# A change to a kernel

A Trainium2 kernel in Tile for eight cores. Each change is traced through the code before it is run; then its result is given, and at the end why.

## The inputs

From the reference program:

~~~python
D_MODEL = 1024
BATCH = 1
SEQ = 1024
DEPTH = 1
D_PLE = 256
RWKV_WIDTH = D_MODEL // 2
HEAD_SIZE = 64
N_HEADS = RWKV_WIDTH // HEAD_SIZE
POOL_WIDTH = D_MODEL - RWKV_WIDTH
POOL_WINDOWS = (2, 4, 8, 16)
N_POOL_GROUPS = len(POOL_WINDOWS)
POOL_GROUP = POOL_WIDTH // N_POOL_GROUPS
DECAY_LORA = 64
AAA_LORA = 64
GATE_LORA = 128
RWKV_SPLITS = (RWKV_WIDTH, 2 * RWKV_WIDTH, 3 * RWKV_WIDTH, 3 * RWKV_WIDTH + DECAY_LORA, 3 * RWKV_WIDTH + DECAY_LORA + AAA_LORA)
RWKV_IN = 3 * RWKV_WIDTH + DECAY_LORA + AAA_LORA + GATE_LORA
IN_WIDTH = RWKV_IN + POOL_WIDTH
D_FF = -(-8 * D_MODEL // (3 * 256)) * 256
ALPHA = (2.0 * DEPTH) ** 0.25
BETA = (8.0 * DEPTH) ** -0.25
LN_EPS = 1e-5
GN_EPS = 1e-5 * HEAD_SIZE
kernel_name = 'hybrid_rwkv7_pool_deepnorm'
~~~

The reference program's inputs, by name, type and shape, before any split over the cores:

~~~text
x: bfloat16 [1, 1024, 1024]
p: bfloat16 [1, 1, 1024, 256]
ln_in_g: bfloat16 [1024]
ln_in_b: bfloat16 [1024]
w_in: bfloat16 [1, 1024, 2304]
mu_shift: bfloat16 [1, 1792]
w0: bfloat16 [1, 512]
wl_up: bfloat16 [1, 64, 512]
a0: bfloat16 [1, 512]
al_up: bfloat16 [1, 64, 512]
gl_up: bfloat16 [1, 128, 512]
k_k: bfloat16 [1, 512]
k_a: bfloat16 [1, 512]
r_k: bfloat16 [1, 8, 64]
lnx_g: bfloat16 [1, 512]
lnx_b: bfloat16 [1, 512]
pool_w: bfloat16 [1, 4, 128, 128]
pool_scale: bfloat16 [1, 512]
w_out: bfloat16 [1, 1024, 1024]
ln1_g: bfloat16 [1, 1024]
ln1_b: bfloat16 [1, 1024]
ffn_gate: bfloat16 [1, 1024, 2816]
ffn_up: bfloat16 [1, 1024, 2816]
ffn_down: bfloat16 [1, 2816, 1024]
pl_proj: bfloat16 [1, 256, 1024]
pl_gate: bfloat16 [1, 1024, 1024]
ln2_g: bfloat16 [1, 1024]
ln2_b: bfloat16 [1, 1024]
~~~

## The kernel

This version passes the check below. Parts that the changes do not touch are left out, as marked.

~~~python
import ml_dtypes
import numpy as np
import concourse.bass as bass
from concourse import mybir
from concourse.kernels.custom_comms.mesh import tile_mesh_alltoall_device
from concourse.libnrt import PhysicalAddress, get_dma_mask_from_physical, logical_to_physical_core_id
from contextlib import ExitStack
AF = mybir.ActivationFunctionType
OP = mybir.AluOpType
BF = mybir.dt.bfloat16
F32 = mybir.dt.float32
ALL = ("core_a", "core_b", "hbm")
GROUPS = [list(range(8))]
CDEC = float(np.exp(-0.5))
ALPHA = float(2.0 ** 0.25)
LN_EPS = 1e-5
GN_EPS = 1e-5 * 64
NFF = 22
LEVELS = (2, 4, 8, 16, 32)
WIDE = ("ident", "rst", "up_s", "up_i", "cen", "ones")
HALF = ("id64", "us64", "u1", "l2", "l4", "l8", "l16", "l32")
KO = (0, 4, 1, 5, 2, 6, 3, 7)
# ... lines 23 to 43 left out
    def upper(b):
        return ((s // (2 * b)) == (t // (2 * b))) & ((t // b) % 2 == 1) & ((s // b) % 2 == 0)
# ... lines 46 to 71 left out
def kernel(tc, ins, outs):
    nc = tc.nc
    out = outs[0]
    V, A, G, PE, SP = nc.vector, nc.scalar, nc.gpsimd, nc.tensor, nc.sync
# ... lines 76 to 79 left out
    NT = tab.shape[1]
# ... lines 81 to 84 left out
    def cm(h, j):
        return (j // 2) * 4 + h * 2 + (j % 2)
    with ExitStack() as top:
# ... lines 88 to 92 left out
        masks = cp.tile([128, NT], BF, name="masks")
        wz = cp.tile([128, 512], BF, name="wz")
        V.memset(wz[:], 0.5)
        def warm(n, t):
            for _ in range(n):
                PE.matmul(t, lhsT=wz[:, 0:128], rhs=wz[:, 0:t.shape[-1]], start=True, stop=True)
        def mk(n):
            if n in WIDE:
                o = WIDE.index(n) * 128
                return masks[:, o:o + 128]
            o = len(WIDE) * 128 + HALF.index(n) * 64
            return masks[:, o:o + 64]
        ident = mk("ident")
        A.preload_act_table_set("natural_log_exp_and_others")
        xo = f1.tile([128, 1024], BF, name="xo")
        SP.dma_start(out=xo[:, 0:512], in_=ins["x"][0, :, 0:512])
        A.dma_start(out=xo[:, 512:1024], in_=ins["x"][0, :, 512:1024])
        vrA = f1.tile([18, 128], BF, name="vrA")
        A.dma_start(out=vrA[0:8, :], in_=ins["ln_in_g"].rearrange("(k p) -> k p", p=128))
        SP.dma_start(out=vrA[8:16, :], in_=ins["ln_in_b"].rearrange("(k p) -> k p", p=128))
        G.dma_start(out=masks[:, 0:256], in_=tab_d[:, 0:256])
        G.dma_start(out=masks[:, 256:NT], in_=tab_d[:, 256:NT])
        A.dma_start(out=vrA[16:18, :], in_=ins["mu_shift"][0, 1536:1792].rearrange("(j c) -> j c", j=2))
        wsl = f1.tile([128, 8, 448], BF, name="wsl")
# ... lines 117 to 121 left out
        mub = f1.tile([128, 1, 64], BF, name="mub")
        for i_, o_ in ((0, 512),):
            SP.dma_start(out=mub[:, i_, :], in_=ins["mu_shift"][0:1, bass.ds(pid * 64 + o_, 64)].to_broadcast([128, 64]))
        wsh = f1.tile([128, 1, 8, 64], BF, name="wsh")
        vrB = f1.tile([10, 128], BF, name="vrB")
        vrC = fa.tile([20, 128], BF, name="vrC")
        def dup(r, n):
            return vrB[r:r + n, :].rearrange("j (h c) -> j h c", h=2)
        wal = cp.tile([128, 64], BF, name="wal")
        G.dma_start(out=wal[0:64, :], in_=ins["wl_up"][0])
        G.dma_start(out=wal[64:128, :], in_=ins["al_up"][0])
        for r, nm in ((2, "w0"), (3, "a0"), (4, "k_k")):
            G.dma_start(out=dup(r, 1), in_=ins[nm][0:1, :].unsqueeze(1).to_broadcast([1, 2, 64]))
        G.dma_start(out=dup(5, 1), in_=ins["k_a"][0:1, :].unsqueeze(1).to_broadcast([1, 2, 64]))
        G.dma_start(out=dup(6, 1), in_=ins["r_k"][0, 0:1, :].unsqueeze(1).to_broadcast([1, 2, 64]))
# ... lines 137 to 142 left out
        glt = cp.tile([128, 64], BF, name="glt")
        lgx = cp.tile([128, 64], BF, name="lgx")
        lbx = cp.tile([128, 64], BF, name="lbx")
        bandt = cp.tile([128, 4, 128], BF, name="bandt")
        edget = cp.tile([128, 2, 4, 16], BF, name="edget")
        vecA = cp.tile([128, 18], F32, name="vecA")
        derl = cp.tile([128, 2], F32, name="derl")
        vec = cp.tile([128, 30], F32, name="vec")
        der = cp.tile([128, 16], F32, name="der")
        ybT = cp.tile([128, 4, 128], BF, name="ybT")
        ycat = cp.tile([128, 8, 64], BF, name="ycat")
        ysend = cp.tile([128, 8, 64], BF, name="ysend")
        pin = cp.tile([128, 256], BF, name="pin")
        plp = cp.tile([128, 2, 1024], BF, name="plp")
        hTo = cp.tile([128, 8, 130], BF, name="hTo")
        G.memset(hTo[:, :, 0:2], 0.0)
        hTa = cp.tile([128, 8, 128], BF, name="hTa")
        zs = cp.tile([128, 3, 2, 256], BF, name="zs")
        lgg = cp.tile([128, 8, 64], BF, name="lgg")
        bvg = cp.tile([128, 8, 64], BF, name="bvg")
        epsg = cp.tile([128, 1], F32, name="epsg")
        V.memset(epsg[:], GN_EPS)
        epsl = cp.tile([128, 1], F32, name="epsl")
        V.memset(epsl[:], LN_EPS)
        ln15 = cp.tile([128, 1], F32, name="ln15")
        V.memset(ln15[:], 15.0 * float(np.log(2.0)))
        rst = fa.tile([128, 4, 128], BF, name="rst")
        G.tensor_copy(out=rst[:], in_=mk("rst").unsqueeze(1).to_broadcast([128, 4, 128]))
        def ln_stats(halves, pool, tagp):
            st = pool.tile([128, 2, 6], F32, name=tagp + "st")
            mv = pool.tile([128, 2], F32, name=tagp + "mv")
            rs = pool.tile([128, 1], F32, name=tagp + "rs")
            nb = pool.tile([128, 1], F32, name=tagp + "nb")
            for q in range(2):
                V.bn_stats(out=st[:, q, :], in_=halves[q])
            V.bn_aggr(out=mv[:], in_=st[:])
            A.activation(rs[:], mv[:, 1:2], AF.Ln, bias=epsl[:])
            A.activation(rs[:], rs[:], AF.Exp, scale=-0.5)
            V.scalar_tensor_tensor(out=nb[:], in0=mv[:, 0:1], scalar=-1.0, in1=rs[:], op0=OP.mult, op1=OP.mult)
            return rs, nb
# ... lines 183 to 197 left out
        hTe = [f1.tile([128, 8, 4, 130], BF, name="hTe%d" % i) for i in range(2)]
        lsend = f1.tile([128, 2, 130], BF, name="lsend")
        lg = fa.tile([128, 8, 2, 130], BF, name="lg")
        pm = top.enter_context(tc.psum_pool(name="pm", bufs=1))
        def bank(shape, dt=F32, nm="b"):
            return pm.tile(shape, dt, name=nm, tag="ps", bufs=6)
        def bank2(shape, dt=F32, nm="c"):
            return pm.tile(shape, dt, name=nm, tag="psq", bufs=2)
        UN = {"k": (256, 8), "r": (320, 7), "v": (384, 9)}
        zp = {n: bank([128, 2, 256], F32, "z" + n) for n in UN}
        ACTE, PEE, DVEE = mybir.EngineType.Activation, mybir.EngineType.PE, mybir.EngineType.DVE
        zwarm = zp["v"][:].rearrange("p a b -> p (a b)")
        with tc.manual_schedule(engines={ACTE, PEE, DVEE}):
            rs0, nb0 = ln_stats([xo[:, 0:512], xo[:, 512:1024]], f1, "o")
            warm(8, zwarm)
            vps = bank2([128, 32], BF, "vps")
            PE.transpose(vps[:, 0:18], vrA[:], ident[0:18, 0:18])
            warm(1, zwarm)
            xh = f1.tile([128, 1024], BF, name="xh")
            V.tensor_scalar(out=xh[:, 0:512], in0=xo[:, 0:512], scalar1=rs0[:], scalar2=nb0[:], op0=OP.mult, op1=OP.add)
# ... lines 218 to 225 left out
            t1l = f1.tile([128, 2, 128], F32, name="t1l")
            for j in range(2):
                A.activation(t1l[:, j, :], psl[j][:], AF.Identity, scale=derl[:, j:j + 1])
                V.scalar_tensor_tensor(out=lsend[:, j, 1:128], in0=psl[j][:, 0:127], scalar=vecA[:, 16 + j:17 + j], in1=t1l[:, j, 1:128], op0=OP.mult, op1=OP.add)
                V.tensor_scalar(out=lsend[:, j, 128:130], in0=psl[j][:, 126:128], scalar1=vecA[:, 16 + j:17 + j], scalar2=None, op0=OP.mult)
            A.copy(lsend[:, :, 0], t1l[:, :, 0])
            for i_, n in ((0, "k"),):
                wn = wsl[:, :, UN[n][0]:UN[n][0] + 64]
                V.tensor_tensor(out=wsh[:, i_], in0=wn, in1=mub[:, i_:i_ + 1, :].to_broadcast([128, 8, 64]), op=OP.mult)
                V.tensor_tensor(out=wn, in0=wn, in1=wsh[:, i_], op=OP.subtract)
            V.tensor_scalar(out=hTa[:], in0=hTo[:, :, 2:130], scalar1=ALPHA, scalar2=None, op0=OP.mult)
            A.preload_act_table_set("exp_and_others")
            def vrows(r_, n_, o_):
                vps = bank2([128, 32], BF, "vps2")
                PE.transpose(vps[:, 0:n_], r_[:], ident[0:n_, 0:n_])
                V.tensor_copy(out=vec[:, o_:o_ + n_], in_=vps[:, 0:n_])
            warm(5, zwarm)
            vrows(vrB, 10, 0)
            V.tensor_scalar(out=der[:, 0:10], in0=vec[:, 0:10], scalar1=-1.0, scalar2=1.0, op0=OP.mult, op1=OP.add)
            V.tensor_scalar(out=der[:, 2:4], in0=vec[:, 2:4], scalar1=0.5, scalar2=None, op0=OP.mult)
            V.tensor_scalar(out=der[:, 4:5], in0=vec[:, 5:6], scalar1=0.5, scalar2=None, op0=OP.mult)
            V.tensor_scalar(out=der[:, 5:6], in0=vec[:, 5:6], scalar1=-0.5, scalar2=1.0, op0=OP.mult, op1=OP.add)
            warm(6, zwarm)
        PLE = mybir.EngineType.Pool
        order = ExitStack()
# ... lines 251 to 261 left out
        wout = wp.tile([128, 8, 1024], BF, name="wout", offset=0)
        gate = [wp.tile([128, 8, 1408], BF, name="gate%d" % i, offset=16384 + i * 22528) for i in range(2)]
        up = [wp.tile([128, 8, 1408], BF, name="up0", offset=16384 + 45056)]
        wu = wp.tile([128, 8, 512], BF, name="wu", offset=16384 + 67584)
        seed = hTe[1][0:1, 0, 0, 2:3]
        G.tensor_copy(out=wu[0:1, 0, 0:1], in_=seed)
        hTl = cp.tile([128, 8, 32], BF, name="hTl")
        G.tensor_copy(out=wout[0:1, 0, 0:1], in_=seed)
        G.tensor_copy(out=gate[0][0:1, 0, :].rearrange("p (q c) -> p q c", q=2)[:, :, 0], in_=hTe[1][0:1, 0, 0, 2:4])
        G.tensor_copy(out=up[0][0:1, 0, :].rearrange("p (q c) -> p q c", q=2)[:, :, 0], in_=hTe[1][0:1, 0, 0, 2:4])
        poolw = cp.tile([128, 4, 128], BF, name="poolw")
        G.tensor_copy(out=poolw[0:1, 0, 0:1], in_=seed)
        G.tensor_copy(out=glt[0:1, 0:1], in_=seed)
        G.tensor_copy(out=lgx[0:1, 0:1], in_=seed)
        G.tensor_copy(out=lbx[0:1, 0:1], in_=seed)
        G.tensor_copy(out=bandt[0:1, 0, 0:1], in_=seed)
        G.tensor_copy(out=edget[0:1, 0, 0, 0:1], in_=seed)
        G.tensor_copy(out=pin[0:1, 0:1], in_=seed)
        G.tensor_copy(out=plp[0:1, 0, 0:1], in_=seed)
        G.tensor_copy(out=gate[1][0:1, 0, 0:1], in_=seed)
        SP.dma_start(out=wu[:], in_=winv[:, :, 1792:2304])
        def halo(piece):
            V.tensor_copy(out=hTe[piece][:, 1:8, :, 1], in_=hTe[piece][:, 0:7, :, 129])
        def zmm(n, piece, which=(0, 1), ks=range(4)):
            col = UN[n][0]
            taps = 2 if n == "k" else 1
            for tap in which[:taps]:
                for k in ks:
                    kk_ = piece * 4 + k
                    lt = wsl[:, kk_, col:col + 64] if tap == 0 else wsh[:, 0, kk_, :]
                    for q in range(2):
                        for h in range(2):
                            c0 = q * 4 + h * 2
                            PE.matmul(zp[n][64 * h:64 * h + 64, q, :], lhsT=lt, rhs=hTe[piece][:, c0:c0 + 2, k, 2 - tap:130 - tap], start=(piece == 0 and tap == 0 and k == 0 and q == 0), stop=(piece == 1 and tap == taps - 1 and k == 3 and q == 1))
        E32 = ("thw", "cs", "nrm", "csm")
        def ta(shape, dt, nm):
            if nm in ("sq", "rn", "rk"):
                return fa.tile(shape, dt, name=nm, tag="e16", bufs=2)
            if nm in E32:
                return fa.tile(shape, dt, name=nm, tag="e32", bufs=4)
            return fa.tile(shape, dt, name=nm)
        twd = ta([64, 8, 128], BF, "twd")
        psw = bank([128, 2, 256], F32, "psw")
        psa = bank([128, 2, 256], F32, "psa")
        thw = ta([128, 512], F32, "thw")
        tha = ta([128, 512], BF, "tha")
# ... lines 308 to 322 left out
        ane = ta([128, 512], BF, "ane")
        aq = ta([128, 4, 2, 128], BF, "aq")
        bn = ta([128, 4, 128], BF, "bn")
        k2 = ta([128, 512], BF, "k2")
        kt = ta([128, 4, 128], BF, "kt")
        rk = ta([128, 512], BF, "rk")
        rz = zs[:, 1].rearrange("p a b -> p (a b)")
        vz = zs[:, 2].rearrange("p a b -> p (a b)")
        def c4(t):
            return t[:].rearrange("p (a b) -> p a b", a=4)
        t1s = {}
        t2s = {}
        def shift_a(n):
            vi = UN[n][1]
            ps = zp[n]
            t1s[n] = t1 = fa.tile([128, 2, 256], F32, name="t1", tag="t1", bufs=1)
            t2s[n] = t_ = fa.tile([128, 2, 256], BF, name="t2", tag="t2", bufs=1)
            G.memset(t_[0:64, 0, 0:1], 0.0)
            A.activation(t1[:], ps[:], AF.Identity, scale=der[:, vi:vi + 1])
        def shift_b(n):
            vi = UN[n][1]
            ps, t_ = zp[n], t2s[n]
            A.activation(t_[:, :, 1:256], ps[:, :, 0:255], AF.Identity, scale=vec[:, vi:vi + 1])
            A.activation(t_[64:128, :, 0], ps[0:64, :, 255], AF.Identity, scale=vec[0:64, vi:vi + 1])
            A.activation(t_[0:64, 1, 0:1], ps[64:128, 0, 255:256], AF.Identity, scale=vec[64:128, vi:vi + 1])
        def shift_g(n):
            u = list(UN).index(n)
            G.tensor_tensor(out=zs[:, u], in0=t1s[n][:], in1=t2s[n][:], op=OP.add)
        R2 = (slice(0, 64), slice(64, 128))
        def half(n, k):
            return mk(n).unsqueeze(1).to_broadcast([128, k, 64])
        LTd = ta([128, 8, 64], BF, "LTd")
        LTo = ta([64, 8, 64], BF, "LTo")
        U = fa.tile([128, 8, 64], BF, name="U", tag="U", bufs=2)
        M = fa.tile([128, 8, 64], BF, name="M", tag="M", bufs=2)
        bks = {}
        def bscores(jp):
            bks[jp] = bk = [bank([128, 2, 128]) for _ in range(2)]
            for m in range(2):
                for h in range(2):
                    j = jp * 2 + m
                    hs = R2[h]
                    PE.matmul(bk[h][0:64, m, 0:128], lhsT=bn[hs, j, 0:64], rhs=aq[hs, j, 0, :], start=True, stop=True)
                    PE.matmul(bk[h][64:128, m, 0:64], lhsT=bn[hs, j, 64:128], rhs=aq[hs, j, 0, 64:128], start=True, stop=True)
        def bevac(jp):
            gs = slice(jp * 4, jp * 4 + 4)
            for h in range(2):
                c0 = cm(h, jp * 2)
                V.tensor_tensor(out=LTd[:, c0:c0 + 2, :], in0=bks[jp][h][:, :, 0:64], in1=half("us64", 2), op=OP.mult)
            V.tensor_tensor(out=LTd[:, gs, :], in0=LTd[:, gs, :], in1=half("id64", 4), op=OP.add)
            V.tensor_tensor(out=U[:, gs, :], in0=LTd[:, gs, :], in1=half("u1", 4), op=OP.mult)
            ps = bank2([128, 4, 64])
            for i in range(4):
                for r in R2:
                    PE.matmul(ps[r, i, :], lhsT=U[r, jp * 4 + i, :], rhs=mk("id64")[r, :], start=True, stop=True)
            A.copy(M[:, gs, :], ps[:])
        uT = cp.tile([128, 2, 512], BF, name="uT")
        ups = {}
        def umm(ks):
            if 0 in ks:
                ups[0] = bank2([128, 512], F32, "ups")
            for k in ks:
                PE.matmul(ups[0][:], lhsT=hTo[:, k, 2:130], rhs=wu[:, k, :], start=(k == 0), stop=(k == 7))
        def uhalo():
            ups[1] = bank([128, 512], F32, "uph")
            for a in range(2):
                for j in range(4):
                    PE.matmul(ups[1][32 * j:32 * j + 32, :], lhsT=hTl[:, 2 * j + a, :], rhs=wu[:, 2 * j + a, :], start=(a == 0), stop=(a == 1), tile_position=(0, 32 * j))
        with tc.manual_schedule(engines={ACTE, PEE, DVEE}):
            halo(0)
# ... lines 393 to 395 left out
            for q in range(2):
                for h in range(2):
                    c0 = q * 4 + h * 2
                    PE.matmul(psa[64 * h:64 * h + 64, q, :], lhsT=wal[64:128, :], rhs=lg[64:128, c0:c0 + 2, 0, 0:128], start=True, stop=True)
            zmm("r", 0, (0,), (0, 1))
            for q in range(2):
                for h in range(2):
                    c0 = q * 4 + h * 2
                    PE.matmul(psw[64 * h:64 * h + 64, q, :], lhsT=wal[0:64, :], rhs=twd[:, c0:c0 + 2, :], start=True, stop=True)
            zmm("r", 0, (0,), (2, 3))
            A.activation(tha[:], psa[:].rearrange("p a b -> p (a b)"), AF.Tanh, bias=der[:, 3:4], scale=0.5)
# ... lines 407 to 409 left out
            V.tensor_scalar(out=ane[:], in0=tha[:], scalar1=-0.5, scalar2=-0.5, op0=OP.mult, op1=OP.add)
            V.tensor_scalar(out=k2[:], in0=tha[:], scalar1=der[:, 4:5], scalar2=der[:, 5:6], op0=OP.mult, op1=OP.add)
            halo(1)
            zmm("k", 1)
# ... lines 414 to 422 left out
            kz = zp["k"][:].rearrange("p a b -> p (a b)")
            A.activation(kk[:], kz, AF.Identity, scale=vec[:, 4:5])
            V.tensor_tensor(out=sq[:], in0=kk[:], in1=kk[:], op=OP.mult)
            V.tensor_tensor(out=k2[:], in0=k2[:], in1=kz, op=OP.mult)
            psn = bank2([128, 512], F32, "psn")
            PE.matmul(psn[:], lhsT=mk("ones"), rhs=sq[:], start=True, stop=True)
            zmm("v", 0, ks=(2, 3))
            zmm("v", 1)
# ... lines 431 to 435 left out
            A.activation(eqx[:, :, 1:129], csm[:], AF.Exp, scale=-CDEC)
            shift_a("r")
            QS = (slice(0, 256), slice(256, 512))
            for qs in QS:
                V.tensor_scalar(out=nrm[:, qs], in0=psn[:, qs], scalar1=1e-24, scalar2=None, op0=OP.max)
            for qs in QS:
                A.activation(nrm[:, qs], nrm[:, qs], AF.Ln, scale=float(2.0 ** 30))
                A.activation(rn[:, qs], nrm[:, qs], AF.Exp, bias=ln15[:], scale=-0.5)
            V.tensor_tensor(out=c4(ane), in0=c4(ane), in1=ek[:], op=OP.mult)
            for q in range(2):
                qs = QS[q]
                js = slice(q * 2, q * 2 + 2)
                V.tensor_tensor(out=kkn[:, qs], in0=kk[:, qs], in1=rn[:, qs], op=OP.mult)
                V.tensor_tensor(out=aq[:, js, 0, :], in0=c4(kkn)[:, js], in1=eqx[:, js, 0:128], op=OP.mult)
                V.tensor_tensor(out=bn[:, js], in0=c4(kkn)[:, js], in1=c4(ane)[:, js], op=OP.mult)
            A.activation(f64[:], e64[:], AF.Exp, scale=-CDEC)
            bscores(0)
            umm(range(2))
            bscores(1)
            for h in range(2):
                A.copy(ff[64 * h:64 * h + 64, :].rearrange("p (q m) -> p q m", q=2), f64[:].rearrange("p (q h m) -> p q h m", q=2, h=2)[:, :, h, :])
            umm(range(2, 4))
            shift_b("r")
            bevac(0)
            umm(range(4, 6))
            bevac(1)
            for jp in range(2):
                for h in range(2):
                    c0 = cm(h, jp * 2)
                    A.copy(LTo[:, c0:c0 + 2, :], bks[jp][h][0:64, :, 64:128])
        shift_g("r")
        G.tensor_tensor(out=aq[:, :, 1, :], in0=rz.rearrange("p (a b) -> p a b", a=4), in1=eqx[:, :, 1:129], op=OP.mult)
        G.tensor_tensor(out=kt[:], in0=c4(k2), in1=ek[:], op=OP.mult)
        bc = {}
        def bc_load(nm, pool, **kw):
            t = pool.tile([128, 1024], BF, name="bc_" + nm, **kw)
            if nm.startswith("ln1"):
                G.tensor_copy(out=t[0:1, 0:1], in_=ycat[0:1, 0, 0:1])
            SP.dma_start(out=t[:], in_=ins[nm][0].unsqueeze(0).to_broadcast([128, 1024]))
            bc[nm] = t
        gv = ins["ffn_gate"][0].rearrange("(k p) c -> p k c", p=128)
        uv = ins["ffn_up"][0].rearrange("(k p) c -> p k c", p=128)
        def w_load(wt, src, q):
            SP.dma_start(out=wt[q // 2][:, :, (q % 2) * 704:(q % 2) * 704 + 704], in_=src[:, :, q * 704:q * 704 + 704])
        def w_part(wt, src, lo, hi):
            SP.dma_start(out=wt[1][:, :, lo:hi], in_=src[:, :, 1408 + lo:1408 + hi])
# ... lines 482 to 497 left out
        def t2(shape, dt, nm):
            return f2.tile(shape, dt, name=nm)
        QbT = t2([128, 8, 128], BF, "QbT")
        AkT = t2([128, 8, 128], BF, "AkT")
        QkT = t2([128, 8, 128], BF, "QkT")
        U6 = t2([128, 8, 128], BF, "U6")
        vtok = t2([128, 8, 64], BF, "vtok")
        vcen = t2([128, 8, 64], BF, "vcen")
        ktok = t2([128, 8, 64], BF, "ktok")
        btok = t2([128, 8, 64], BF, "btok")
        ga = t2([128, 8, 2, 64], BF, "ga")
        gtok = t2([128, 8, 64], BF, "gtok")
        bon = t2([128, 8], F32, "bon")
        PT = t2([128, 8, 64], BF, "PT")
        QhT = t2([128, 8, 128], BF, "QhT")
        ones = t2([128, 1], BF, "ones")
        kh = ta([128, 4, 128], BF, "kh")
        bh = ta([128, 4, 128], BF, "bh")
        up_s = mk("up_s").unsqueeze(1)
        up_i = mk("up_i").unsqueeze(1)
        G.memset(U6[64:128, :, 0:64], 0.0)
        G.memset(ones[:], 1.0)
        dF = fa.tile([64, 8, 64], F32, name="dF", tag="e32", bufs=4)
        G.tensor_tensor(out=dF[:], in0=ident[0:64, 0:64].unsqueeze(1).to_broadcast([64, 8, 64]), in1=f64[:].unsqueeze(2).to_broadcast([64, 8, 64]), op=OP.mult)
        def level(M, U, b, f1_, f2_, f3_, fpe):
            last = b == 32
            X = fa.tile([128, 8, 64], BF, name="X", tag="X", bufs=2)
            M2 = fa.tile([128, 8, 64], BF, name="M2", tag="M", bufs=2)
            U2 = U6 if last else fa.tile([128, 8, 64], BF, name="U2", tag="U", bufs=2)
            for g in range(2):
                gs = slice(g * 4, g * 4 + 4)
                ps = bank([128, 4, 64])
                if g == 0 and b > 2:
                    warm(1 if b == 4 else 2, ps[:].rearrange("p a b -> p (a b)"))
                for i in range(4):
                    for r in R2:
                        PE.matmul(ps[r, i, :], lhsT=LTd[r, g * 4 + i, :], rhs=M[r, g * 4 + i, :], start=True, stop=True)
                V.tensor_tensor(out=X[:, gs, :], in0=ps[:], in1=half("l%d" % b, 4), op=OP.mult)
            fpe()
            f1_()
            for g in range(2):
                gs = slice(g * 4, g * 4 + 4)
                ps = bank([128, 4, 64])
                for i in range(4):
                    for r in R2[:1] if last else R2:
                        PE.matmul(ps[r, i, :], lhsT=U[r, g * 4 + i, :], rhs=X[r, g * 4 + i, :], start=True, stop=True)
                if last:
                    A.copy(M2[0:64, gs, :], ps[0:64])
                else:
                    A.copy(M2[:, gs, :], ps[:])
                ps = bank([128, 4, 64])
                for i in range(4):
                    for r in R2:
                        PE.matmul(ps[r, i, :], lhsT=X[r, g * 4 + i, :], rhs=U[r, g * 4 + i, :], start=True, stop=True)
                cpy = (lambda o, i: V.tensor_copy(out=o, in_=i)) if g == 0 else A.copy
                if last:
                    for r in R2:
                        cpy(U2[r, gs, r], ps[r])
                else:
                    cpy(U2[:, gs, :], ps[:])
                if g == 0:
                    f2_()
            f3_()
            return M2, U2
        def none():
            pass
        kb = {}
        def kscores(jp, h):
            kb[jp, h] = bk = bank2([128, 2, 256])
            for m in range(2):
                j = jp * 2 + m
                PE.matmul(bk[:, m, :], lhsT=kt[R2[h], j, :], rhs=aq[R2[h], j, :, :].rearrange("p a b -> p (a b)"), start=True, stop=True)
        def amask(jp, h):
            c0 = cm(h, jp * 2)
            V.tensor_tensor(out=AkT[:, c0:c0 + 2, :], in0=kb[jp, h][:, :, 0:128], in1=up_s.to_broadcast([128, 2, 128]), op=OP.mult)
        def qmask(jp, h):
            c0 = cm(h, jp * 2)
            A.copy(QkT[:, c0:c0 + 2, :], kb[jp, h][:, :, 128:256])
            G.tensor_tensor(out=QkT[:, c0:c0 + 2, :], in0=QkT[:, c0:c0 + 2, :], in1=up_i.to_broadcast([128, 2, 128]), op=OP.mult)
        qb = {}
        def qscores(jp, h):
            qb[jp, h] = bk = bank2([128, 2, 128])
            for m in range(2):
                j = jp * 2 + m
                PE.matmul(bk[:, m, :], lhsT=bn[R2[h], j, :], rhs=aq[R2[h], j, 1, :], start=True, stop=True)
        def bmask(jp, h):
            c0 = cm(h, jp * 2)
            V.tensor_tensor(out=QbT[:, c0:c0 + 2, :], in0=qb[jp, h][:], in1=up_i.to_broadcast([128, 2, 128]), op=OP.mult)
        def totok(src, dst, cen=False, late=False):
            ps = bank([128, 4, 128], F32 if cen else BF, "tk")
            for j in range(4):
                if cen:
                    PE.matmul(ps[:, j, :], lhsT=src[:, j, :], rhs=mk("cen"), start=True, stop=True)
                else:
                    PE.transpose(ps[:, j, :], src[:, j, :], ident)
            def evac(q, cpy=A.copy):
                cpy(dst[:, q * 4:q * 4 + 4, :].rearrange("p (h m) c -> p m h c", h=2), ps[:, 2 * q:2 * q + 2, :].rearrange("p m (h c) -> p m h c", h=2))
            if late:
                return lambda q: evac(q, lambda o, i: V.tensor_copy(out=o, in_=i))
            evac(0)
            evac(1)
        vz4 = vz.rearrange("p (a b) -> p a b", a=4)
        def gatep():
            psg = bank([128, 8, 64])
            for c in range(8):
                PE.matmul(psg[:, c, :], lhsT=sgd[:, c, :], rhs=glt[:], start=True, stop=True)
            A.copy(gtok[:], psg[:])
        def bonus():
            for h in range(2):
                psb = bank([128, 8])
                for j in range(4):
                    c = cm(h, j)
                    PE.matmul(psb[:, c:c + 1], lhsT=rk[R2[h], j * 128:(j + 1) * 128], rhs=ones[R2[h], :], start=True, stop=True)
                A.copy(bon[:].rearrange("p (q h m) -> p q h m", q=2, h=2)[:, :, h], psb[:].rearrange("p (q h m) -> p q h m", q=2, h=2)[:, :, h])
        order.enter_context(tc.manual_schedule(engines={ACTE, PEE, DVEE}))
        yex = ExitStack()
        ycc = yex.enter_context(tc.collective(replica_groups=GROUPS, shared_outs=[ycat[:]], sems=1))
        if True:
            def vshift():
                shift_b("v")
                shift_g("v")
            M, U = level(M, U, 2, none, none, lambda: (umm(range(6, 8)), uhalo(), shift_a("v"), A.copy(uT[:, 0, :], ups[0][:]), V.memset(PT[64:128], 0.0), V.memset(QhT[64:128], 0.0)), lambda: (vrows(vrC, 20, 10), totok(aq[:, :, 0, :], ga[:, :, 1, :])))
            G.tensor_copy(out=bandt[:, :, 0:16], in_=edget[:, 0])
            for j in range(4):
                G.tensor_scalar(out=bh[:, j, :], in0=bn[:, j, :], scalar1=ff[:, j:j + 1], scalar2=None, op0=OP.mult)
            M, U = level(M, U, 4, none, lambda: amask(0, 0), lambda: (qmask(0, 0), vshift()), lambda: (kscores(0, 0)))
            for j in range(4):
                G.tensor_scalar(out=kh[:, j, :], in0=kt[:, j, :], scalar1=ff[:, j:j + 1], scalar2=None, op0=OP.mult)
            G.tensor_scalar(out=rk[:], in0=rz, scalar1=vec[:, 6:7], scalar2=None, op0=OP.mult)
            G.tensor_tensor(out=rk[:], in0=rk[:], in1=k2[:], op=OP.mult)
            M, U = level(M, U, 8, none, lambda: (amask(0, 1), bmask(0, 0)), lambda: (qmask(0, 1), gatep()), lambda: (kscores(0, 1), qscores(0, 0)))
            M, U = level(M, U, 16, none, lambda: (amask(1, 0), bmask(0, 1)), lambda: (qmask(1, 0), totok(vz4, vcen[:], True)), lambda: (kscores(1, 0), qscores(0, 1)))
            M, U = level(M, U, 32, none, lambda: (amask(1, 1), bmask(1, 0)), lambda: qmask(1, 1), lambda: (kscores(1, 1), qscores(1, 0)))
            dT = t2([128, 4, 128], BF, "dT")
            def pool_band():
                psd = bank([128, 4, 128], F32, "psd")
                for g in range(4):
                    PE.matmul(psd[:, g, :], lhsT=uT[:, 0, g * 128:g * 128 + 128], rhs=bandt[:, g, :], start=(g == 0), stop=False)
                for g in range(4):
                    PE.matmul(psd[:, g, 0:16], lhsT=uT[:, 1, g * 128:g * 128 + 128], rhs=edget[:, 1, g, :], start=False, stop=(g == 3))
                return psd
            cols = ((0, 512), (512, 768), (768, 1024))
            def hmix(n):
                lo, hi = cols[n]
                mix.append((bank if n < 2 else bank2)([128, hi - lo], F32, "mixp"))
                for k in range(lo // 128, hi // 128):
                    PE.matmul(mix[n][:, k * 128 - lo:k * 128 - lo + 128], lhsT=hTa[:, k, :], rhs=ident, start=(k * 128 == lo), stop=False)
            mix = []
            X = fa.tile([128, 8, 64], BF, name="X6", tag="X", bufs=2)
            ps = bank([128, 8, 64])
            warm(2, ps[:].rearrange("p a b -> p (a b)"))
            for c in range(8):
                PE.matmul(ps[64:128, c, :], lhsT=LTo[:, c, :], rhs=M[0:64, c, :], start=True, stop=True)
            psA = bank([128, 8, 64])
            for c in range(8):
                PE.matmul(psA[:, c, :], lhsT=AkT[:, c, :], rhs=vcen[:, c, :], start=True, stop=True)
            V.tensor_copy(out=X[64:128, 0:4, :], in_=ps[64:128, 0:4, :])
            A.copy(X[64:128, 4:8, :], ps[64:128, 4:8, :])
            totok(bh[:], btok[:])
            vev = totok(vz4, vtok[:], late=True)
            ps = bank([128, 8, 64])
            warm(1, ps[:].rearrange("p a b -> p (a b)"))
            for c in range(8):
                PE.matmul(ps[0:64, c, :], lhsT=X[64:128, c, :], rhs=U[64:128, c, 64:128], start=True, stop=True)
            V.tensor_copy(out=ga[:, 0:4, 0, :], in_=psA[:, 0:4, :])
            A.copy(ga[:, 4:8, 0, :], psA[:, 4:8, :])
            vev(0)
            V.tensor_copy(out=U[0:64, 0:4, 64:128], in_=ps[0:64, 0:4, :])
            A.copy(U[0:64, 4:8, 64:128], ps[0:64, 4:8, :])
            qscores(1, 1)
            bonus()
            totok(kh[:], ktok[:])
            hmix(0)
            bmask(1, 1)
            vev(1)
            V.tensor_copy(out=uT[:, 1, :], in_=ups[1][:])
            ua = t2([128, 8, 2, 64], BF, "ua")
            for g in range(2):
                ps = bank([128, 4, 128])
                for i in range(4):
                    c = g * 4 + i
                    PE.matmul(ps[:, i, :], lhsT=U[:, c, :], rhs=ga[:, c].rearrange("p a b -> p (a b)"), start=True, stop=True)
                (V.tensor_copy if g == 0 else A.copy)(ua[:, g * 4:g * 4 + 4].rearrange("p c a b -> p c (a b)"), ps[:])
            def pmap(g):
                gs = slice(max(g * 4, 1), g * 4 + 4)
                psp = bank([64, 4, 64])
                for c in range(gs.start, gs.stop):
                    PE.matmul(psp[:, c - g * 4, :], lhsT=ua[:, c, 1, :], rhs=btok[:, c, :], start=True, stop=True)
                V.tensor_tensor(out=PT[0:64, gs], in0=psp[:, gs.start - g * 4:4], in1=dF[:, gs], op=OP.add)
            def qhat(cs_):
                ps = bank([64, 4, 128], F32, "qh")
                for i, c in enumerate(cs_):
                    h, j = (c % 4) // 2, (c // 4) * 2 + c % 2
                    PE.matmul(ps[:, i, :], lhsT=ua[:, c, 1, :], rhs=QbT[:, c, :], start=True, stop=False)
                    PE.matmul(ps[:, i, :], lhsT=ident[:, R2[h]], rhs=aq[:, j, 1, :], start=False, stop=True)
                A.copy(QhT[0:64, cs_.start:cs_.stop, :], ps[:, 0:len(cs_), :])
            ssq = t2([128, 8], F32, "ssq")
            ysq = fa.tile([128, 8, 64], F32, name="ysq", tag="e32", bufs=4)
            yc = fa.tile([128, 8, 64], BF, name="yc", tag="e16", bufs=2)
            psos = {}
            def gn_square(lo, hi):
                if hi - lo == 1:
                    A.activation(ysq[:, lo], psos[lo][:, 0], AF.Square, accum_out=ssq[:, lo:hi])
                else:
                    A.activation(ysq[:, lo:hi], psos[lo][:], AF.Square)
            def gn_sum(lo, hi):
                V.tensor_reduce(out=ssq[:, lo:hi], in_=ysq[:, lo:hi], axis=mybir.AxisListType.X, op=OP.add)
            def gn_rs(lo, hi):
                A.activation(ssq[:, lo:hi], ssq[:, lo:hi], AF.Ln, bias=epsg[:], scale=1.0 / 64)
                A.activation(ssq[:, lo:hi], ssq[:, lo:hi], AF.Exp, scale=-0.5)
            def gn_gain(lo, hi):
                V.tensor_tensor(out=yc[:, lo:hi], in0=psos[lo][:], in1=lgg[:, lo:hi], op=OP.mult)
            def gn_out(e, lo, hi):
                e.tensor_tensor(out=yc[:, lo:hi], in0=yc[:, lo:hi], in1=ssq[:, lo:hi].unsqueeze(2).to_broadcast([128, hi - lo, 64]), op=OP.mult)
                e.tensor_tensor(out=ysend[:, lo:hi], in0=yc[:, lo:hi], in1=bvg[:, lo:hi], op=OP.add)
            Ss = {}
            psq = {}
            def base(c):
                if c < 7:
                    psq[c] = bank2([128, 64], F32, "psq")
                    PE.matmul(psq[c][:], lhsT=ktok[:, c:c + 2, :].rearrange("p a b -> p (a b)"), rhs=vcen[:, c, :], start=True, stop=False)
                    PE.matmul(psq[c][:], lhsT=btok[:, c:c + 2, :].rearrange("p a b -> p (a b)"), rhs=ua[:, c, 0, :], start=False, stop=(c == 0))
            def state(c):
                Ss[c] = Sn = f2.tile([128, 64], BF, name="S", tag="S", bufs=7)
                if c:
                    PE.matmul(psq[c][:], lhsT=PT[:, c:c + 2, :].rearrange("p a b -> p (a b)"), rhs=Ss[c - 1][:], start=False, stop=True)
                V.tensor_copy(out=Sn[:], in_=psq[c][:])
                base(c + 1)
            def opart(lo, hi):
                pso = bank([128, hi - lo, 64], F32, "pso")
                psos[lo] = pso
                for c in range(lo, hi):
                    PE.matmul(pso[:, c - lo, :], lhsT=QkT[:, c, :], rhs=vcen[:, c, :], start=(c == lo), stop=False)
                    PE.matmul(pso[:, c - lo, :], lhsT=QbT[:, c, :], rhs=ua[:, c, 0, :], start=False, stop=False)
            def spart(c, lo, hi):
                PE.matmul(psos[lo][:, c - lo, :], lhsT=QhT[:, c, :], rhs=Ss[c - 1][:], start=False, stop=(c == hi - 1))
            def ymix(k):
                for n, (lo, hi) in enumerate(cols):
                    PE.matmul(mix[n][:], lhsT=ybT[:, k, :], rhs=wout[:, 4 + k, lo:hi], start=False, stop=False)
            G.tensor_tensor(out=bvg[:], in0=vtok[:], in1=bon[:].unsqueeze(2).to_broadcast([128, 8, 64]), op=OP.mult)
            G.tensor_tensor(out=bvg[:], in0=bvg[:], in1=lbx[:].unsqueeze(1).to_broadcast([128, 8, 64]), op=OP.add)
            G.tensor_tensor(out=bvg[:], in0=bvg[:], in1=gtok[:], op=OP.mult)
            G.tensor_tensor(out=lgg[:], in0=gtok[:], in1=lgx[:].unsqueeze(1).to_broadcast([128, 8, 64]), op=OP.mult)
            psd = pool_band()
            hmix(1)
            A.copy(dT[:], psd[:])
            base(0)
            state(0)
            pmap(0)
            pmap(1)
            psy = bank([128, 4, 128], F32, "psy")
            for g in range(4):
                PE.matmul(psy[:, g, :], lhsT=poolw[:, g, :], rhs=dT[:, g, :], start=True, stop=True)
            state(1)
            for g in range(3):
                A.activation(ybT[:, g, :], psy[:, g, :], AF.Identity, scale=vec[:, 10 + g:11 + g])
            qhat(range(1, 4))
            state(2)
            V.tensor_scalar(out=ybT[:, 3, :], in0=psy[:, 3, :], scalar1=vec[:, 13:14], scalar2=None, op0=OP.mult)
            opart(0, 4)
            state(3)
            for c in range(1, 4):
                spart(c, 0, 4)
            gn_square(0, 4)
            qhat(range(4, 6))
            state(4)
            gn_sum(0, 4)
            qhat(range(6, 8))
            gn_rs(0, 4)
            opart(4, 6)
            state(5)
            gn_gain(0, 4)
            opart(6, 7)
            state(6)
            spart(4, 4, 6)
            spart(5, 4, 6)
# ... lines 774 to 783 left out
            pT = cp.tile([128, 2, 128], BF, name="pT")
            hmix(2)
            for k in range(4):
                ymix(k)
# ... lines 788 to 792 left out
            gn_out(V, 4, 8)
            A.copy(pT[:], pps[:])
            pqs = []
            def pproj(n):
                pqs.append(bank2([128, 512], F32, "ppp"))
                for k in range(2):
                    PE.matmul(pqs[n][:], lhsT=pT[:, k, :], rhs=plp[:, k, n * 512:n * 512 + 512], start=(k == 0), stop=(k == 1))
            pp = cp.tile([128, 1024], BF, name="pp")
            pproj(0)
            A.copy(pp[:, 0:512], pqs[0][:])
            yinc = ycc.remote_dma_broadcast_einops(ycat[:], ysend[:], remote_sem=ycc.sems[0], rearrange="R P S F -> S P R F")
            fbs.close()
            fas.close()
            up.append(wp.tile([128, 8, 1408], BF, name="up1", offset=16384 + 67584))
# ... lines 807 to 812 left out
        with tc.sbuf_pool(name="back", bufs=1, reuse_waits="tile") as bp:
# ... lines 814 to 817 left out
            down = bp.tile([128, NFF, 1024], BF, name="down")
            if True:
                yps = [bank([128, 2, 128], BF, "yps") for _ in range(2)]
                yaT = bp.tile([128, 4, 128], BF, name="yaT")
                for k in range(4):
                    PE.transpose(yps[k // 2][:, k % 2, :], ycat[:, 2 * k:2 * k + 2, :].rearrange("p a b -> p (a b)"), ident)
                V.tensor_copy(out=yaT[:, 0:2], in_=yps[0][:])
                A.copy(yaT[:, 2:4], yps[1][:])
                for n, (lo, hi) in enumerate(cols):
                    for k in range(4):
# ... lines 828 to 830 left out
                plg = wp.tile([128, 8, 1024], BF, name="plg", offset=0)
# ... lines 832 to 841 left out
                x1 = bp.tile([128, 1024], BF, name="x1", tag="x1", bufs=1)
                st1 = bp.tile([128, 3, 6], F32, name="st1")
                mv1 = bp.tile([128, 2], F32, name="mv1")
                rs1 = bp.tile([128, 1], F32, name="rs1")
                nb1 = bp.tile([128, 1], F32, name="nb1")
# ... lines 847 to 855 left out
                h1T = bp.tile([128, 8, 128], BF, name="h1T")
                pproj(1)
                transpose_affine(x1, h1T, vec, 14, 22, KO, (0, 1, 2, 3))
                A.copy(pp[:, 512:1024], pqs[1][:])
                hb = bp.tile([128, 1024], BF, name="hb")
                G.tensor_tensor(out=hb[:], in0=x1[:], in1=bc["ln1_g"][:], op=OP.mult)
                G.tensor_tensor(out=hb[:], in0=hb[:], in1=bc["ln1_b"][:], op=OP.add)
                fT = bp.tile([128, NFF, 128], BF, name="fT")
                for b in range(6):
                    nb_ = min(4, NFF - 4 * b)
                    pg = bank([128, nb_, 128], F32, "pg")
                    pu = bank([128, nb_, 128], F32, "pu")
                    for wt, ps in ((gate, pg), (up, pu)):
                        first = b == 0 and wt is gate
# ... lines 870 to 872 left out
                    sl = bp.tile([128, 4, 128], BF, name="sl", tag="sl", bufs=2)
                    A.activation(sl[:, 0:nb_, :], pg[:], AF.Silu)
                    V.tensor_tensor(out=fT[:, 4 * b:4 * b + nb_, :], in0=sl[:, 0:nb_, :], in1=pu[:], op=OP.mult)
                ee = bp.tile([128, 1024], F32, name="ee", tag="ee", bufs=1)
                for n in range(2):
                    ns = slice(n * 512, n * 512 + 512)
                    ps = bank([128, 512], F32, "plps")
                    for k in range(8):
                        PE.matmul(ps[:], lhsT=h1T[:, k, :], rhs=plg[:, k, ns], start=(k == 0), stop=(k == 7))
# ... lines 882 to 886 left out
                eeb = bp.tile([128, 1024 - clo], BF, name="eeb")
# ... lines 888 to 892 left out
                h2 = bp.tile([128, 1024], F32, name="h2")
                st = bp.tile([128, 3, 6], F32, name="l2st")
                mv = bp.tile([128, 2], F32, name="l2mv")
                rs = bp.tile([128, 1], F32, name="l2rs")
                nb = bp.tile([128, 1], F32, name="l2nb")
                for n, (lo, hi) in enumerate(cuts):
                    ps = bank2([128, hi - lo], F32, "dps")
                    if n == 2:
                        PE.matmul(ps[:], lhsT=ident, rhs=eeb[:], start=True, stop=False)
                    for f in range(NFF):
                        PE.matmul(ps[:], lhsT=fT[:, f, :], rhs=down[:, f, lo:hi], start=(f == 0 and n < 2), stop=(f == NFF - 1))
# ... lines 904 to 909 left out
                ob = [wp.tile([128, hi - lo], BF, name="ob%d" % lo, offset=16384 + 16384 + 4096 + 2 * lo) for lo, hi in outs_]
                every = [wp.tile([128, 8, hi - lo], BF, name="every%d" % lo, offset=16384 + 16 * lo) for lo, hi in outs_]
                xh2 = bp.tile([128, 1024], BF, name="xh2", tag="x1", bufs=1)
# ... lines 913 to 922 left out
            with tc.collective(replica_groups=GROUPS, shared_outs=[e[:] for e in every], sems=2 * len(outs_)) as cc:
                for arm in tc.SwitchCoreId([PLE, mybir.EngineType.SP, ACTE], n=128):
# ... lines 925 to 931 left out
                    else:
# ... lines 933 to 935 left out
                        def put(n, side):
                            lo, hi = outs_[n]
                            if side < 0:
                                A.dma_start(out=out[0, 0:128, lo:hi], in_=ob[n][:])
                                return
                            rs_ = sides[side]
                            here = every[n][:, rs_.start:rs_.stop, :]
                            cc.wait_inc(cc.sems[2 * n + side], incs[side], acquire=[here])
                            SP.dma_start(out=out[0, rs_.start * 128:rs_.stop * 128, lo:hi].rearrange("(r p) f -> p r f", p=128), in_=here)
# ... lines 945 to 947 left out
~~~

## The check

Each version is built for the chip and then run in the instruction-level simulator with its race detector on. The run must end, and the outputs must be finite and agree with the reference within bounds. A version can fail by a data race, a semaphore race, a deadlock, NaN or inf, wrong values, a read of memory that it has not written, or a refusal by the build. The simulator fills memory that was never written with NaN and refuses most reads of bytes that still belong to an earlier tile. Tile gives a tile its slot at its first write; tiles of one tag take their slots in the order in which the code first writes them, while other ready work may be reordered; a deadlock over slots is found when the kernel is built. The race detector takes semaphore waits and drains, with what follows from them, as order. Queue order serves between TensorE's matmuls and transposes, except in the row-tile case below; on another engine it does not order a compute instruction's write after an earlier compute instruction's read, whatever the distance. It also counts as data races, when nothing orders them, two engines on one PSUM bank and 32-partition quadrant, reads included; two matmuls from different row tiles of one tiling mode into one bank and quadrant; and two Pool instructions in which different Q7 cores both read or both write the same 16 partitions, the cores being counted from each operand's start partition. A wait on an engine's compute instruction covers its earlier compute instructions. Most reads of SBUF or PSUM bytes last written under another tensor's name are refused, padding included.

## Change 1, to the kernel above

~~~diff
--- before.py
+++ after.py
@@ -593,9 +593,9 @@
             def evac(q, cpy=A.copy):
                 cpy(dst[:, q * 4:q * 4 + 4, :].rearrange("p (h m) c -> p m h c", h=2), ps[:, 2 * q:2 * q + 2, :].rearrange("p m (h c) -> p m h c", h=2))
             if late:
-                return lambda q: evac(q, lambda o, i: V.tensor_copy(out=o, in_=i))
-            evac(0)
-            evac(1)
+                return evac
+            for q in range(2):
+                evac(q)
         vz4 = vz.rearrange("p (a b) -> p a b", a=4)
         def gatep():
             psg = bank([128, 8, 64])
@@ -616,18 +616,18 @@
             def vshift():
                 shift_b("v")
                 shift_g("v")
-            M, U = level(M, U, 2, none, none, lambda: (umm(range(6, 8)), uhalo(), shift_a("v"), A.copy(uT[:, 0, :], ups[0][:]), V.memset(PT[64:128], 0.0), V.memset(QhT[64:128], 0.0)), lambda: (vrows(vrC, 20, 10), totok(aq[:, :, 0, :], ga[:, :, 1, :])))
+            M, U = level(M, U, 2, none, none, lambda: (umm(range(6, 8)), uhalo(), shift_a("v"), A.copy(uT[:, 0, :], ups[0][:]), V.scalar_tensor_tensor(out=rk[:], in0=rz, scalar=vec[:, 6:7], in1=k2[:], op0=OP.mult, op1=OP.mult)), lambda: (vrows(vrC, 20, 10), totok(aq[:, :, 0, :], ga[:, :, 1, :])))
             G.tensor_copy(out=bandt[:, :, 0:16], in_=edget[:, 0])
             for j in range(4):
                 G.tensor_scalar(out=bh[:, j, :], in0=bn[:, j, :], scalar1=ff[:, j:j + 1], scalar2=None, op0=OP.mult)
             M, U = level(M, U, 4, none, lambda: amask(0, 0), lambda: (qmask(0, 0), vshift()), lambda: (kscores(0, 0)))
             for j in range(4):
                 G.tensor_scalar(out=kh[:, j, :], in0=kt[:, j, :], scalar1=ff[:, j:j + 1], scalar2=None, op0=OP.mult)
-            G.tensor_scalar(out=rk[:], in0=rz, scalar1=vec[:, 6:7], scalar2=None, op0=OP.mult)
-            G.tensor_tensor(out=rk[:], in0=rk[:], in1=k2[:], op=OP.mult)
+            G.memset(PT[64:128], 0.0)
+            G.memset(QhT[64:128], 0.0)
             M, U = level(M, U, 8, none, lambda: (amask(0, 1), bmask(0, 0)), lambda: (qmask(0, 1), gatep()), lambda: (kscores(0, 1), qscores(0, 0)))
             M, U = level(M, U, 16, none, lambda: (amask(1, 0), bmask(0, 1)), lambda: (qmask(1, 0), totok(vz4, vcen[:], True)), lambda: (kscores(1, 0), qscores(0, 1)))
-            M, U = level(M, U, 32, none, lambda: (amask(1, 1), bmask(1, 0)), lambda: qmask(1, 1), lambda: (kscores(1, 1), qscores(1, 0)))
+            M, U = level(M, U, 32, none, none, none, lambda: (kscores(1, 1), qscores(1, 0)))
             dT = t2([128, 4, 128], BF, "dT")
             def pool_band():
                 psd = bank([128, 4, 128], F32, "psd")
@@ -644,40 +644,53 @@
                     PE.matmul(mix[n][:, k * 128 - lo:k * 128 - lo + 128], lhsT=hTa[:, k, :], rhs=ident, start=(k * 128 == lo), stop=False)
             mix = []
             X = fa.tile([128, 8, 64], BF, name="X6", tag="X", bufs=2)
-            ps = bank([128, 8, 64])
-            warm(2, ps[:].rearrange("p a b -> p (a b)"))
-            for c in range(8):
-                PE.matmul(ps[64:128, c, :], lhsT=LTo[:, c, :], rhs=M[0:64, c, :], start=True, stop=True)
-            psA = bank([128, 8, 64])
-            for c in range(8):
-                PE.matmul(psA[:, c, :], lhsT=AkT[:, c, :], rhs=vcen[:, c, :], start=True, stop=True)
-            V.tensor_copy(out=X[64:128, 0:4, :], in_=ps[64:128, 0:4, :])
-            A.copy(X[64:128, 4:8, :], ps[64:128, 4:8, :])
-            totok(bh[:], btok[:])
-            vev = totok(vz4, vtok[:], late=True)
-            ps = bank([128, 8, 64])
-            warm(1, ps[:].rearrange("p a b -> p (a b)"))
-            for c in range(8):
-                PE.matmul(ps[0:64, c, :], lhsT=X[64:128, c, :], rhs=U[64:128, c, 64:128], start=True, stop=True)
-            V.tensor_copy(out=ga[:, 0:4, 0, :], in_=psA[:, 0:4, :])
-            A.copy(ga[:, 4:8, 0, :], psA[:, 4:8, :])
-            vev(0)
-            V.tensor_copy(out=U[0:64, 0:4, 64:128], in_=ps[0:64, 0:4, :])
-            A.copy(U[0:64, 4:8, 64:128], ps[0:64, 4:8, :])
+            psX = [bank([128, 4, 64]) for _ in range(2)]
+            for g in range(2):
+                if g:
+                    warm(1, psX[1][:].rearrange("p a b -> p (a b)"))
+                for i in range(4):
+                    PE.matmul(psX[g][64:128, i, :], lhsT=LTo[:, g * 4 + i, :], rhs=M[0:64, g * 4 + i, :], start=True, stop=True)
+            eb = totok(bh[:], btok[:], late=True)
+            V.tensor_copy(out=X[64:128, 0:4, :], in_=psX[0][64:128])
+            A.copy(X[64:128, 4:8, :], psX[1][64:128])
+            qmask(1, 1)
+            amask(1, 1)
+            psU = []
+            for g in range(2):
+                psU.append(bank([128, 4, 64]))
+                for i in range(4):
+                    c = g * 4 + i
+                    PE.matmul(psU[g][0:64, i, :], lhsT=X[64:128, c, :], rhs=U[64:128, c, 64:128], start=True, stop=True)
+            psA = []
+            for g in range(2):
+                psA.append(bank([128, 4, 64]))
+                for i in range(4):
+                    c = g * 4 + i
+                    PE.matmul(psA[g][:, i, :], lhsT=AkT[:, c, :], rhs=vcen[:, c, :], start=True, stop=True)
+            eb(0)
+            V.tensor_copy(out=U[0:64, 0:4, 64:128], in_=psU[0][0:64])
+            A.copy(U[0:64, 4:8, 64:128], psU[1][0:64])
+            V.tensor_copy(out=ga[:, 0:4, 0, :], in_=psA[0][:])
+            A.copy(ga[:, 4:8, 0, :], psA[1][:])
+            eb(1)
+            ek_ = totok(kh[:], ktok[:], late=True)
+            bmask(1, 0)
             qscores(1, 1)
-            bonus()
-            totok(kh[:], ktok[:])
-            hmix(0)
-            bmask(1, 1)
-            vev(1)
-            V.tensor_copy(out=uT[:, 1, :], in_=ups[1][:])
             ua = t2([128, 8, 2, 64], BF, "ua")
             for g in range(2):
                 ps = bank([128, 4, 128])
                 for i in range(4):
                     c = g * 4 + i
                     PE.matmul(ps[:, i, :], lhsT=U[:, c, :], rhs=ga[:, c].rearrange("p a b -> p (a b)"), start=True, stop=True)
+                if g == 1:
+                    ek_(0)
+                    ek_(1)
                 (V.tensor_copy if g == 0 else A.copy)(ua[:, g * 4:g * 4 + 4].rearrange("p c a b -> p c (a b)"), ps[:])
+            bmask(1, 1)
+            vev = totok(vz4, vtok[:], late=True)
+            bonus()
+            hmix(0)
+            A.copy(uT[:, 1, :], ups[1][:])
             def pmap(g):
                 gs = slice(max(g * 4, 1), g * 4 + 4)
                 psp = bank([64, 4, 64])
@@ -734,6 +747,12 @@
             def ymix(k):
                 for n, (lo, hi) in enumerate(cols):
                     PE.matmul(mix[n][:], lhsT=ybT[:, k, :], rhs=wout[:, 4 + k, lo:hi], start=False, stop=False)
+            base(0)
+            state(0)
+            pmap(0)
+            pmap(1)
+            for q in range(2):
+                vev(q, lambda o, i: V.tensor_copy(out=o, in_=i))
             G.tensor_tensor(out=bvg[:], in0=vtok[:], in1=bon[:].unsqueeze(2).to_broadcast([128, 8, 64]), op=OP.mult)
             G.tensor_tensor(out=bvg[:], in0=bvg[:], in1=lbx[:].unsqueeze(1).to_broadcast([128, 8, 64]), op=OP.add)
             G.tensor_tensor(out=bvg[:], in0=bvg[:], in1=gtok[:], op=OP.mult)
@@ -741,18 +760,14 @@
             psd = pool_band()
             hmix(1)
             A.copy(dT[:], psd[:])
-            base(0)
-            state(0)
-            pmap(0)
-            pmap(1)
+            state(1)
+            qhat(range(1, 4))
+            state(2)
             psy = bank([128, 4, 128], F32, "psy")
             for g in range(4):
                 PE.matmul(psy[:, g, :], lhsT=poolw[:, g, :], rhs=dT[:, g, :], start=True, stop=True)
-            state(1)
             for g in range(3):
                 A.activation(ybT[:, g, :], psy[:, g, :], AF.Identity, scale=vec[:, 10 + g:11 + g])
-            qhat(range(1, 4))
-            state(2)
             V.tensor_scalar(out=ybT[:, 3, :], in0=psy[:, 3, :], scalar1=vec[:, 13:14], scalar2=None, op0=OP.mult)
             opart(0, 4)
             state(3)
~~~

### Trace

**1. Hunks, in order.**
- `totok`: `late` now returns `evac` itself, whose default copy engine is ACT. The early path loops q = 0, 1.
- Level 2's third function loses two DVE memsets (PT, QhT upper halves) and gains one DVE `scalar_tensor_tensor` into `rk`. The two Pool instructions that made `rk` go, and Pool memsets of `PT[64:128]` and `QhT[64:128]` take their place.
- Level 32 loses `amask(1,1)`, `bmask(1,0)` and `qmask(1,1)`, which reappear later.
- The block after level 32 is split into half-banks `psX`, `psU`, `psA` (tag "ps", 6 slots) with late evacuations `eb`, `ek_`, `vev`. `qscores(1,1)`, `bonus`, `hmix(0)` and the `uT[:,1]` copy move, the last from DVE to ACT.
- `base(0)`, `state(0)` and both `pmap` calls move before the `bvg` chain, and the `vtok` evacuation joins them. `state(1)`, `qhat(1..3)` and `state(2)` move before `psy`.

**2. Is `evac` called with the right engine and data?** It closes over its own call's `ps` and `dst`. `eb(0)`, `eb(1)`, `ek_(0)` and `ek_(1)` take `A.copy`; `vev(q, lambda o, i: V.tensor_copy(...))` passes DVE. For q=0 it writes `dst[:, 0:4]` from `ps[:, 0:2]`, for q=1 `dst[:, 4:8]` from `ps[:, 2:4]`, so all eight chunks are written. Each of these three banks is read by one engine only.

**3. Is `rk` computed from written data?** `rz` is `zs[:,1]`, written by `shift_g("r")`, which stands before the levels. `k2` was finished by DVE before `kt` was formed. `vec[:,6:7]` comes from `vrows(vrB, 10, 0)`. All inputs start at partition 0 in SBUF, so the different-quadrant hang that the Trainium skill describes under VectorE does not arise. Shapes are [128,512] on each side. Tag "e16" has two slots and first writes in the order sq, rn, rk, yc; sq's reader is the `psn` matmul, long issued, so `rk` gets its slot. DVE waits here for Pool's `shift_g("r")`, whose inputs come from ACT instructions earlier in program order, so no cycle forms. The product differs from the old one by one bf16 rounding less.

**4. Do the Pool memsets reach PT and QhT before they are read?** `PT[64:128]` is first read by `state(1)` and `QhT[64:128]` by `spart`, both far later in code, and the memsets are traced before them. Their lower halves are written by `pmap` (chunks 1..7) and `qhat` (1..7). `state` reads `PT[:, c:c+2]` for c = 1..6, chunks 1..7. Nothing unwritten is read.

**5. Can those memsets race as Pool instructions?** They start at partition 64, so core 0 writes partitions 64–79, where core 4 does so in a 128-partition instruction such as the `kh` ones. Does any other Pool instruction write or read these bytes of PT or QhT? None is printed: `pmap` writes from DVE, `qhat` from ACT. So no two cores touch one datum. If the rule counted partitions without regard to the bytes, the pairing with `kh` would matter, and the printed lines do not show what wait would stand between them. One observation bears on this: `G.memset(U6[64:128, :, 0:64], 0.0)` next to `G.memset(ones[:], 1.0)` is the same shape with disjoint bytes and no data dependence. That does not settle the byte reading, since some wait may stand between those two as well, and some doubt stays.

**6. Tag "psq" (two slots).** Level 32's extra function first writes kb(1,1) and qb(1,0); the previous pair, kb(1,0) and qb(0,1), was drained in level 16 by `amask(1,0)`, `qmask(1,0)` and `bmask(0,1)`. Then `qmask(1,1)` (ACT) and `amask(1,1)` (DVE) read kb(1,1), and `bmask(1,0)` reads qb(1,0), all before `qscores(1,1)` in code. qb(1,1) therefore gets a slot. `bmask(1,1)` follows the `ua` loop. `base(0)` needs one slot: qb(1,0)'s is free. `base(1)`, inside `state(0)`, takes the one freed by `bmask(1,1)`. Afterwards `base(c+1)` takes the slot of `psq[c-1]`, already copied by `state(c-1)`. No slot waits on a later instruction.

**7. Tag "ps" (six slots).** On entry only `ups[1]` is held.
- psX[0], psX[1], tk(bh): 4 live.
- The X copies stand before psU in code; psU[0] and psU[1] take the fifth and sixth slots if nothing is free yet.
- psA[0] and psA[1] need two releases: psX[0] after `V.tensor_copy(out=X[64:128, 0:4, :], ...)`, psX[1] after the ACT copy. Both precede, and psU's matmuls wait for them anyway. Live: uph, tk, U0, U1, A0, A1 = 6.
- ACT then runs eb(0), the U copy, the ga copy, eb(1); DVE runs its U and ga copies. All depend only on PE work already issued. tk(kh) takes a freed slot.
- The `ua` banks: uph, tk(kh), two = 4. `ek_` frees tk(kh) before the ACT copy.
- tk(vz), two psb, mix[0], plus uph and at most the last `ua` bank: 6. That bank's ACT copy was issued earlier.
- `A.copy(uT[:, 1, :], ups[1][:])` then frees uph. `pmap` has two banks over mix[0] and tk(vz), and `vev` frees tk(vz) before `pool_band`.

At psy: mix[0], mix[1], a drained qh. The later sequence is unchanged. No cycle is found.

**8. PSUM contents and row tiles.** `psX[g][64:128]` is written from LTo partitions 0–63, and psX[1] is warmed first over all 128 partitions by a full-array matmul, ordered by the TensorE queue. psU is written only at [0:64], from row tile 64, and read only as `psU[g][0:64]`; its unwarmed upper half stays unread. Each bank carries one row tile of a mode. Every one of these matmuls has `start=True, stop=True`, so clearing a bank's bits harms no partial sum. The U copies give [64,4,64] on both sides.

**9. Shared bank kb(1,1).** ACT's copy and DVE's mask both read it. Tile orders two engines on one bank, and ACT's copy comes first in code, with nothing ahead of it waiting on `amask`. Closed.

**10. Moved reads.** AkT chunks 6:8 (`cm(1,2)` = 6) are written by `amask(1,1)` before psA. QbT 4:6 and 6:8 are written before `qhat` and `opart`; QkT 6:8 likewise, with its Pool mask traced earlier. `ga[:,:,0]` and `U[0:64,:,64:128]` are whole before `ua`. `btok` is complete through eb(1) before `pmap`, and `ktok` through `ek_` before `base(0)`. `vtok` and `bon` precede `bvg`. `uT[:,1]` precedes `pool_band`, `dT` precedes `psy`, and `psy` precedes its four `ybT` readers.

**11. Weighing.** No fault follows from the printed lines. The riskiest new accesses are the Pool memsets that begin at partition 64; the line that closes them is the lone Pool write of those bytes, `G.memset(PT[64:128], 0.0)`, with its QhT twin. Second is the six-slot peak at psA, closed by the X copies ahead of it. The forecast is that the version will pass, with the Pool core rule as the main doubt.

Verdict before the run: it passes the check (chance of passing: 80 in 100).

### Result

The version passed the check.

## Why change 1 passed

A near version read memory that it had not written, or went out of bounds:

~~~text
concourse.bass_interp.WorkerFailure: Worker process crashed during simulation: 1 (exit code 1), 2 (exit code 1), 3 (exit code 1), 4 (exit code 1), 5 (exit code 1), 6 (exit code 1), 7 (exit code 1), 8 (exit code 1)
Worker 1 raised RuntimeError: Attempt to read data for sbuf tensor vtok_622 (id: 90) accessed memory that's potentially conflicting with
- wsl_123 (line 116, id: 10)
(The other workers' errors are in this exception's `raised`, and on stderr.)
~~~

From that version to this one:

~~~diff
--- before.py
+++ after.py
@@ -748,8 +748,4 @@
                 for n, (lo, hi) in enumerate(cols):
                     PE.matmul(mix[n][:], lhsT=ybT[:, k, :], rhs=wout[:, 4 + k, lo:hi], start=False, stop=False)
-            G.tensor_tensor(out=bvg[:], in0=vtok[:], in1=bon[:].unsqueeze(2).to_broadcast([128, 8, 64]), op=OP.mult)
-            G.tensor_tensor(out=bvg[:], in0=bvg[:], in1=lbx[:].unsqueeze(1).to_broadcast([128, 8, 64]), op=OP.add)
-            G.tensor_tensor(out=bvg[:], in0=bvg[:], in1=gtok[:], op=OP.mult)
-            G.tensor_tensor(out=lgg[:], in0=gtok[:], in1=lgx[:].unsqueeze(1).to_broadcast([128, 8, 64]), op=OP.mult)
             base(0)
             state(0)
@@ -758,4 +754,8 @@
             for q in range(2):
                 vev(q, lambda o, i: V.tensor_copy(out=o, in_=i))
+            G.tensor_tensor(out=bvg[:], in0=vtok[:], in1=bon[:].unsqueeze(2).to_broadcast([128, 8, 64]), op=OP.mult)
+            G.tensor_tensor(out=bvg[:], in0=bvg[:], in1=lbx[:].unsqueeze(1).to_broadcast([128, 8, 64]), op=OP.add)
+            G.tensor_tensor(out=bvg[:], in0=bvg[:], in1=gtok[:], op=OP.mult)
+            G.tensor_tensor(out=lgg[:], in0=gtok[:], in1=lgx[:].unsqueeze(1).to_broadcast([128, 8, 64]), op=OP.mult)
             psd = pool_band()
             hmix(1)
~~~

The easiest place to break was the deferred evacuation of `vtok`. In the old code `vev(0)` and `vev(1)` ran well before the `bvg` chain. Now `vev = totok(vz4, vtok[:], late=True)` only fills a PSUM bank, and `vtok` is first written by `vev(q, lambda o, i: V.tensor_copy(out=o, in_=i))`, after `pmap(1)`. What keeps the kernel right is that `G.tensor_tensor(out=bvg[:], in0=vtok[:], ...)` stands after that loop.

The near version has the same lines with the four Pool instructions ahead of `base(0)`, so the `bvg` product is traced before any write of `vtok`. Tile takes dependencies from the accesses as traced; a read before the first write has no writer to wait for. Its message names `vtok_622` as the tensor read and `wsl_123` as the conflicting one: the bytes likely still counted as the earlier weight tile's. The rule, from the message and the check's text, is that most reads of bytes last written under another tensor's name are refused, this one among them.

The other delayed tiles are also written first: `btok` by `eb(0)`, `eb(1)` and `ktok` by `ek_`, all before `base(0)`, their first reader, and `AkT`, `QbT`, `QkT` before their matmuls.

On a chip. No chip run of this version is shown, and a pass in the simulator leaves that open.

The trace in hindsight. The forecast was right. Step 10 decided it, with "`vtok` and `bon` precede `bvg`", though in few words; step 2 had shown both halves of `vtok` written. Step 11 ranked the Pool memsets and the six-slot peak as the riskiest and left out the `vtok` order, which the near version broke. Step 7 is false in "at most the last `ua` bank: 6": `uph`, `tk(vz)`, two `psb`, `mix[0]` and that bank are six, but the first `ua` bank and `tk(kh)` may still be live too, so demand can pass six; copies issued earlier on DVE and ACT free them, so no cycle follows. Step 11 closes the memsets by the lone Pool write of those bytes, but the check's rule speaks of 16 partitions, not bytes, so that line does not close them. The pass shows that the checker accepted the memsets from partition 64 in this version; it does not show whether disjoint bytes or some wait made them acceptable.

To carry over. When a change delays a tile's first write, such as an evacuation turned into a later call, check that every reader of that tile, on every engine, stands after the new write in code order.
